# A change to a kernel

A Trainium2 kernel in raw Bass. Each change is traced through the code before it is run; then its result is given, and at the end why.

## The inputs

From the reference program:

~~~python
D_MODEL = 1024
BATCH = 1
SEQ = 512
DEPTH = 1
GRID_W = 64
CTX_LEN = 256
EPS = 1e-6
NA_HEADS = 8
HEAD_DIM = 64
NA_WIDTH = NA_HEADS * HEAD_DIM
NA_ROWS = 8
NA_COLS = 16
ROPE_THETA = 10000.0
SSD_HEADS = 8
SSD_HEAD_DIM = 64
SSD_WIDTH = SSD_HEADS * SSD_HEAD_DIM
SSD_GROUPS = 2
SSD_STATE = 128
SSD_CONV = 3
SSD_CHUNK = 128
GN = SSD_GROUPS * SSD_STATE
XBC_WIDTH = SSD_WIDTH + 2 * GN
MIX_WIDTH = NA_WIDTH + SSD_WIDTH
IN_WIDTH = 3 * NA_WIDTH + SSD_WIDTH + XBC_WIDTH + 2 * SSD_HEADS
D_FF = 2816
FFN_CONV = 3
N_MIXERS = 2
ATT_Q_HEADS = 16
ATT_KV_HEADS = 4
ATT_GROUP = ATT_Q_HEADS // ATT_KV_HEADS
ATT_HEAD_DIM = 64
WINDOW = 128
ATT_BLOCK = 128
REL_BUCKETS = 32
REL_MAX_DIST = 128
RET_HEADS = 4
RET_QK_DIM = D_MODEL // RET_HEADS
RET_V_DIM = 2 * RET_QK_DIM
RET_CHUNK = 128
ROPE_BASE = 10000.0
FFN_HIDDEN = -(-8 * D_MODEL // (3 * 256)) * 256
_drawn_inputs = setup_inputs
def setup_inputs(seed=0):
    out = dict(first_inputs(seed))
    for name, value in second_inputs(seed + 1).items():
        if name != "x":
            out[name + "_2"] = value
    return out
def setup_inputs(seed=0):
    import zlib
    import numpy as np
    out = dict(_drawn_inputs(seed))
    spreads = {}
    factors = {'ctx': 17.372,
     'rpb': 7.085,
     'ssd_conv_b': 8.0,
     'ssd_d': 8.0,
     'ffn_conv_b': 8.0,
     'att_sink_2': 8.0,
     'mix_norm_pre_2': 4.493,
     'mix_norm_post_2': 3.291,
     'ffn_norm_pre_2': 3.019,
     'ffn_norm_post_2': 4.415,
     'c_ctx': 5.075}
    for name, (base, spread) in spreads.items():
        noise = np.random.default_rng([zlib.crc32(name.encode()), seed]).standard_normal(out[name].shape)
        drawn = base * np.exp(spread * noise) if base else spread * noise
        out[name] = __import__('jax').numpy.asarray(drawn.astype(out[name].dtype))
    for name, factor in factors.items():
        out[name] = (out[name] * factor).astype(out[name].dtype)
    return out
~~~

## The kernel

This version passes the check below. Parts that the changes do not touch are left out, as marked.

~~~python
from contextlib import ExitStack
import concourse.bass as bass
import numpy as np
from concourse import mybir
ALU = mybir.AluOpType
ACT = mybir.ActivationFunctionType
F32 = mybir.dt.float32
F32R = mybir.dt.float32r
AX_X = mybir.AxisListType.X
P = 128
D = 1024
DC = D // P
S = 512
CTX = 256
ROWS = 8
# ... lines 16 to 18 left out
HEADS = 8
# ... lines 20 to 24 left out
BLK = 2048
# ... lines 26 to 37 left out
for _n, _w in [("norm1", 8), ("norm2", 8), ("final", 8), ("mixpre", 8), ("mixpost", 8), ("ffnpre", 8),
               ("ffnpost", 8), ("ssdnorm", 4), ("conv", 32), ("d", 4), ("fconv", 4 * FC), ("adab", 48),
               ("adab2", 48), ("cvec", 16), ("c2", 8), ("sink", 16), ("dtb", 16), ("alog", 16), ("relb", 16)]:
    PCOL[_n] = (_at, _w)
# ... lines 42 to 48 stand in the diff
ARENA = 28672
A_HCTX, A_ACC1, A_VT, A_VCT, A_XSCT, A_BCT = 0, 2048, 6144, 8192, 9216, 10240
A_KT, A_KCT, A_X, A_XST, A_BT, A_CT, A_COS, A_SIN, A_TMP = 10752, 12800, 13824, 17920, 19968, 20992, 22016, 22528, 23040
# ... lines 52 to 58 stand in the diff
A_OVER = 8192
A_ASIDE = {57: 0, 58: 4096, 90: 8192, 91: 12288}
class Chain:
# ... lines 62 to 67 left out
    def loop(self, i, per):
        self.turn, self.per, self.at = i * per, per, self.n
# ... lines 70 to 72 left out
def build(nc, T):
    es = ExitStack()
    with es:
# ... lines 76 to 79 left out
        ps = [es.enter_context(nc.psum_tensor(f"bank{i}", [P, 512], F32)) for i in range(8)]
# ... lines 81 to 91 left out
        ysq_buf = sb("y_squares", [P, S])
        wdt_hl = sb("w_dt_parts", [P, DC * 32], F32R)
# ... lines 94 to 96 left out
        over = sb("arena_rounded", [P, 16384], F32R)
        sb("arena_end", [P, ARENA - A_OVER - 16384])
        def view(tensor, at, *dims):
            v = tensor[:, at:at + int(np.prod(dims))]
            if len(dims) == 2:
                return v.rearrange("p (a b) -> p a b", b=dims[1])
            if len(dims) == 3:
                return v.rearrange("p (a b c) -> p a b c", b=dims[1], c=dims[2])
            return v
        def view4(tensor, at, a, b, c):
            return tensor[:, at:at + a * b * c].rearrange("p (a b c) -> p a b c", b=b, c=c)
        def A(at, *dims):
            return view(arena, at, *dims)
        def par_(name, rows=P):
            return par[0:rows, PCOL[name][0]:PCOL[name][0] + PCOL[name][1]]
        def con_(name):
            return con[:, CCOL[name][0]:CCOL[name][0] + CCOL[name][1]]
        ident, trif, trib, ones = con_("ident"), con_("trif"), con_("trib"), con_("ones")
# ... lines 115 to 124 left out
        neg_a = small[:, 368:384]
        neg_sink, sink_in, ctx_top = view(small, 256, 16), view(small, 272, 16), view(small, 288, 16)
        dtok = view(small, 520, 6, 32)
        cscol = view(small, 712, 2, 48)
        tmp48 = view(small, 808, 2, 48)
        wend = view(small, 904, 2, 48)
# ... lines 131 to 142 left out
        dve_ch = sem("dve_chain")
# ... lines 144 to 159 left out
        add_left, add_right, x_left, x_right, x_bias, x_root, x_inv, xn_left, xn_right = map(sem, (
            "add_left", "add_right", "x_left", "x_right", "x_bias", "x_root", "x_inv", "xn_left", "xn_right"))
        at1 = {n: sem(f"att1_{n}") for n in ("scores", "top", "nmax", "probs", "rinv", "norm", "ptr", "pt", "pv", "ohi", "olo")}
# ... lines 163 to 169 stand in the diff
        row_slot = [ada[:, 0:BLK], ada[:, BLK:], A(A_ACC1, BLK), A(A_ACC1 + BLK, BLK)]
        X, XR, HC = A(A_X, DC, S), A(A_XR, DC, S), A(A_HCTX, DC, CTX)
        row1, row2 = A(A_ROW1, 1024), A(A_ROW2, 1024)
        HID = A(A_HID, FC, S)
        q1, kT, kcT, vcT = A(A_QT, 4, S), A(A_KT, 4, S), A(A_KCT, 4, CTX), A(A_VCT, 4, CTX)
        xsT, xscT, bT, bcT, cT, zT = (A(A_XST, 4, S), A(A_XSCT, 4, CTX), A(A_BT, 2, S), A(A_BCT, 2, CTX),
                                      A(A_CT, 2, S), A(A_ZT, 4, S))
        vkey, vctx, xtok, btok = A(A_VKEY, 8, 512), A(A_VCTX, 2, 512), A(A_XTOK, 6, 512), A(A_BTOK, 6, 256)
        cosT, sinT, tmp = A(A_COS, S), A(A_SIN, S), A(A_TMP, 4, 512)
        bias_tab = [ada[:, 0:BLK], ada[:, BLK:], A(A_BIAS2, BLK)]
        bias_w = [v.rearrange("p (r h c) -> p r h c", h=NA_HEADS, r=8) for v in bias_tab]
        dtraw, dt_col = arena[0:32, A_DTRAW:A_DTRAW + S + CTX], [view(ysq_buf, 96 * k, 6, 16) for k in range(4)]
# ... lines 182 to 185 left out
        def high_aside(act, b):
            act.wait_ge(raw_in[b % 2], 16 * (b // 2 + 1))
            nc.scalar.activation(aside[b][0], w_raw[b % 2][:], ACT.Copy).then_inc(hi_done, 1)
        def low_aside(pool, b):
            pool.wait_ge(hi_done, b + 1)
            for q in range(4):
                part = slice(q * 512, q * 512 + 512)
# ... lines 193 to 203 left out
        def high(act, b, off=0, used=None):
# ... lines 205 to 207 left out
            nc.scalar.activation(w_hi[b % 2][:], w_raw[b % 2][:], ACT.Copy).then_inc(hi_done, 1)
        def low(pool, b, off=0, used=None):
# ... lines 210 to 212 left out
            for q in range(4):
                part = slice(q * 512, q * 512 + 512)
                last = nc.gpsimd.tensor_tensor(w_lo[b % 2][:, part], w_raw[b % 2][:, part], w_hi[b % 2][:, part], ALU.subtract)
            last.then_inc(lo_done, 1)
        def chunk_products(b, ft, bank, k, first=0, final=DC - 1):
            hi, lo = (w[b % 2][:, :].rearrange("p (f k n) -> p f k n", f=2, k=DC) for w in (w_hi, w_lo))
# ... lines 219 to 221 left out
        def products(pe, b, ft, bank, off=0):
# ... lines 223 to 242 left out
        def down_products(pe, b, off, gslot, bank_free=None):
            pe.wait_ge(lo_done, b + 1 + off)
            hi, lo = (w[b % 2][:, :].rearrange("p (k f n) -> p k f n", k=2, f=DC) for w in (w_hi, w_lo))
# ... lines 246 to 264 left out
        def row_product(w, slot, k, t, h, start, stop):
            part, cols = slice(t * P, t * P + P), slice(512 * h, 512 * h + 512)
# ... lines 267 to 304 left out
        def mean(pe, r, buf, bank, n=S):
# ... lines 306 to 308 left out
                last = nc.tensor.matmul(ps[bank][:, t:t + 1], s[:, t * P:(t + 1) * P], con_("mean")[:, 0:1], start=True, stop=True)
# ... lines 310 to 313 left out
                nc.tensor.matmul(ps[bank][:, t:t + 1], buf[:, 2, t * P:(t + 1) * P], con_("mean")[:, 0:1], start=t == 0, stop=False)
# ... lines 315 to 317 left out
                last = nc.tensor.matmul(ps[bank][:, t:t + 1], buf[:, 1, t * P:(t + 1) * P], con_("mean")[:, 0:1], start=False, stop=t == 3)
# ... lines 319 to 323 left out
        def root(act, r, bank, n=S, eps="eps"):
# ... lines 325 to 329 left out
        def spread(pe, r, bank, n=S, of=None):
# ... lines 331 to 351 left out
        def normalise(dve, link, m, src, xn, hb, bank, gain, shift, aside=None):
# ... lines 353 to 398 left out
        NG = 16
        SCORE1, TURN1, WEIGH1 = (4, 5, 6, 0), (1, 2), (7, 3)
        prob1, pt1 = [A(at, 512) for at in A_PROB], [A(at, 4, 256) for at in A_PT]
        def attention1_pe(pe, turns):
# ... lines 403 to 417 left out
            def turn(G, odd):
# ... lines 419 to 424 left out
                for kb in range(4):
                    part = slice(kb * 128, (kb + 1) * 128)
                    last = nc.tensor.transpose(ps[TURN1[u % 2]][:, part], prob1[u % 4][:, part], ident)
                last.then_inc(s["ptr"], 1)
            def weigh(G):
# ... lines 430 to 435 left out
                for kb in range(4):
                    for odd in range(2):
                        head, half = slice(128 * j + 64 * odd, 128 * j + 64 * odd + 64), slice(128 * odd, 128 * odd + 128)
# ... lines 439 to 450 left out
        def out1(G):
            j, t = G // 4, G % 4
            hi, lo = (h[:, j:j + 1, :].rearrange("p a (r t c) -> p (a t) r c", r=ROWS, t=4)[:, t] for h in (h_hi, h_lo))
            return hi, lo, ps[WEIGH1[G % 2]][:, 0:128].rearrange("p (r c) -> p r c", r=ROWS)
        def attention1_act(act, turns):
# ... lines 456 to 463 left out
            def copy(G, odd):
# ... lines 465 to 470 left out
                nc.scalar.activation(pt1[G % 2][:, :, 128 * odd:128 * odd + 128],
                                     ps[TURN1[u % 2]][:, :].rearrange("p (k q) -> p k q", k=4), ACT.Copy).then_inc(s["pt"], 1)
            def out_high(G):
                act.wait_ge(s["pv"], G + 1)
                hi, lo, src = out1(G)
                nc.scalar.activation(hi, src, ACT.Copy).then_inc(s["ohi"], 1)
# ... lines 477 to 488 left out
        def attention1_dve(dve, turns):
            s = at1
            def top(G, odd):
                j, t, u = G // 4, G % 4, 2 * G + odd
                local = ps[SCORE1[u % 4]][:, 0:256].rearrange("p (r c) -> p r c", r=ROWS)
                col = slice(u % 16, u % 16 + 1)
                dve.wait_ge(s["scores"], u + 1)
                nc.vector.tensor_reduce(ctx_top[:, col], ps[SCORE1[u % 4]][:, 256:512], AX_X, ALU.min).then_inc(s["top"], 1)
                dve.wait_ge(s["top"], u + 1)
                nc.vector.tensor_tensor_reduce(out=local, in0=local, in1=bias_w[VARIANT[t]][:, :, 2 * j + odd, :], scale=-1.0,
                                               scalar=ctx_top[:, col], op0=ALU.add, op1=ALU.min,
                                               accum_out=neg_max[:, col]).then_inc(s["nmax"], 1)
# ... lines 501 to 504 left out
            def out_low(G):
                dve.wait_ge(s["ohi"], G + 1)
                hi, lo, src = out1(G)
                nc.vector.tensor_tensor(lo, src, hi, ALU.subtract).then_inc(s["olo"], 1)
            for G in turns:
# ... lines 510 to 517 left out
                if G in (7, 9, 11, 13):
# ... lines 519 to 523 left out
                    part = slice(q * 512, q * 512 + 512)
                    last = nc.vector.tensor_tensor(w_lo[1][:, part], w_raw[1][:, part], w_hi[1][:, part], ALU.subtract)
                    if q == 3:
# ... lines 527 to 532 stand in the diff
                pool.wait_ge(s["rinv"], u // 2 + 1)
                nc.gpsimd.tensor_scalar(prob1[u % 4], prob1[u % 4], row_inv[:, u % 16:u % 16 + 1], 1.0,
                                        ALU.mult, ALU.mult).then_inc(s["norm"], 1)
                if u in (9, 13, 17, 21):
# ... lines 537 to 540 left out
                    part = slice(q * 512, q * 512 + 512)
                    last = nc.gpsimd.tensor_tensor(w_lo[0][:, part], w_raw[0][:, part], w_hi[0][:, part], ALU.subtract)
                    if q == 3:
                        last.then_inc(lo_done, 1)
        NG = 16
# ... lines 546 to 550 left out
        def span2(G):
            g, t = G // 4, G % 4
            lo, hi = max(t - 1, 0), min(t + 1, 3) + 1
# ... lines 554 to 559 left out
        def attention2_pe(pe, ahead):
            s = at2
            def scores(G, hq):
                g, t, lo, hi = span2(G)
# ... lines 564 to 570 left out
            def turn(G, hq):
                g, t, lo, hi = span2(G)
# ... lines 573 to 577 left out
                for kb in range(hi - lo):
                    part = slice(kb * 128, (kb + 1) * 128)
                    last = nc.tensor.transpose(ps[hq][:, part], prob2[:, (4 * G + hq) % 8, part], ident)
                last.then_inc(s["ptr"], 1)
            def weigh(G):
                g, t, lo, hi = span2(G)
# ... lines 584 to 621 left out
        def pair_of(G, pair):
            at = 4 * (G % 4) + 2 * pair
            return slice(at, at + 2)
        def attention2_act(act, ahead):
            s = at2
            def exp(G, hq):
                g, t, lo, hi = span2(G)
# ... lines 629 to 635 left out
            def copy(G, hq):
                g, t, lo, hi = span2(G)
# ... lines 638 to 682 left out
        def attention2_dve(dve, link, ahead):
# ... lines 684 to 686 left out
            def top(G, hq):
                g, t, lo, hi = span2(G)
# ... lines 689 to 709 left out
            def copy(G):
                g, t, lo, hi = span2(G)
# ... lines 712 to 751 left out
        def attention2_pool(pool):
            s = at2
            for G in range(NG):
                g, t, lo, hi = span2(G)
                for hq in range(4):
                    if hq % 2 == 0:
                        pool.wait_ge(s["rinv"], 2 * G + hq // 2 + 1)
                    u, w = 4 * G + hq, 128 * (hi - lo)
                    nc.gpsimd.tensor_scalar(prob2[:, u % 8, 0:w], prob2[:, u % 8, 0:w], row_inv[:, u % 16:u % 16 + 1], 1.0,
                                            ALU.mult, ALU.mult).then_inc(s["norm"], 1)
                if G in (8, 9, 10, 11):
                    if G == 8:
                        pool.wait_ge(hi_done, B_O + 2)
                    part = slice((G - 8) * 512, (G - 8) * 512 + 512)
                    last = nc.gpsimd.tensor_tensor(w_lo[0][:, part], w_raw[0][:, part], w_hi[0][:, part], ALU.subtract)
                    if G == 11:
                        last.then_inc(lo_done, 1)
        hin = A(A_HIN, 8, 512)
# ... lines 770 to 778 stand in the diff
        AFTER = [[None, 0, 1, 2, 3], [None, 3, 2, 1, 0]]
        tri = [trif, trib]
        def heads(v):
            return v.rearrange("p (h q) -> p h q", h=8)
        def groups(v):
            return v.rearrange("p (g e) i -> p g e i", g=2)
        def chunk_of(v, c):
            return v[:, :, c * 128:(c + 1) * 128]
        def ssd_pool():
            pool = nc.gpsimd
            pool.wait_ge(sd["wend"], 3)
            for n in range(10):
                d, c = n % 2, ORDER[n % 2][n // 2]
                if n >= 2:
                    pool.wait_ge(sd["st"], n - 1)
                w = wend[:, d, c * 8:(c + 1) * 8].unsqueeze(2).to_broadcast([P, 8, 64])
# ... lines 795 to 807 stand in the diff
                    y_gate(pool, c - 1)
            y_gate(pool, 3)
        def y_gate(pool, c):
            pool.wait_ge(sd["yf"], c + 1)
            nc.gpsimd.tensor_tensor(chunk_of(xsT, c), chunk_of(xsT, c), chunk_of(zT, c), ALU.mult).then_inc(sd["yz"], 1)
        def ssd_pe(pe):
# ... lines 814 to 822 left out
            def sums(c):
                if c:
                    pe.wait_ge(sd["cb"], 2 * c)
                for g in range(2):
                    last = nc.tensor.matmul(ps[0][:, g * 128:(g + 1) * 128], chunk_of(bT, c)[:, g], chunk_of(cT, c)[:, g],
# ... lines 828 to 852 stand in the diff
                    pe.wait_ge(sd["cbf"], 2 * c + d + 1)
                    for h in range(HEADS):
                        out, cols = head_out(h)
                        last = nc.tensor.matmul(out, x_dt[u][:, cols], decay[u][:, h, :], start=False, stop=d == 1 and h >= 6)
                last.then_inc(sd["y"], 1)
            def y_mean(c):
                pe.wait_ge(sd["sq"], c + 1)
                for f in range(4):
# ... lines 861 to 879 stand in the diff
            outputs(3)
            y_mean(2)
            lead_half(2)
            y_mean(3)
            lead_half(3)
        def y_spread(pe):
            pe.wait_ge(sd["root"], 2)
            for t in range(4):
# ... lines 888 to 908 stand in the diff
            y_squares(act, 2)
            y_squares(act, 3)
            act.wait_ge(sd["mean"], 4)
            nc.scalar.activation(y_root, ps[7][:, 0:4], ACT.Sqrt, bias=con_("eps")).then_inc(sd["root"], 1)
            for hp in range(4):
                act.wait_ge(sd["yn"], hp + 1)
                nc.scalar.activation(h_hi[:, 4 + hp, :], xsT[:, hp, :], ACT.Copy).then_inc(sd["hi"], 1)
        def y_squares(act, c):
            act.wait_ge(sd["yz"], c + 1)
            if c:
                act.wait_ge(sd["mean"], c)
            nc.scalar.activation(y_sq, chunk_of(xsT, c), ACT.Square).then_inc(sd["sq"], 1)
        def ssd_dve(dve, link):
            for n in range(10):
                d, k, c = n % 2, n // 2, ORDER[n % 2][n // 2]
                new = state0[:, d, :] if k == 0 else hin[:, 4 * d + AFTER[d][k], :]
                if k:
                    old = state0[:, d, :] if k == 1 else hin[:, 4 * d + AFTER[d][k - 1], :]
                    dec = cdec[:, c * 16 + 8 * d:c * 16 + 8 * d + 8].unsqueeze(2).to_broadcast([P, 8, 64])
                    dve.wait_ge(sd["stf"], n - 1)
                    link(nc.vector.tensor_tensor(heads(new), heads(old), dec, ALU.mult))
                dve.wait_ge(sd["st"], n + 1)
                if k:
                    nc.vector.tensor_tensor(new, new, ps[5 + d][:, :], ALU.add).then_inc(sd["stf"], 1)
# ... lines 933 to 960 stand in the diff
                dve.wait_ge(sd["y"], c + 1)
                for f in range(4):
                    dst = xsT[:, f, c * 128:(c + 1) * 128]
# ... lines 964 to 980 stand in the diff
            dve.wait_ge(sd["root"], 3)
            for hp in range(5):
                if hp < 4:
                    nc.vector.scalar_tensor_tensor(out=xsT[:, hp, :], in0=xsT[:, hp, :], scalar=par_("ssdnorm")[:, hp:hp + 1],
                                                   in1=ps[7][:, :], op0=ALU.mult, op1=ALU.mult).then_inc(sd["yn"], 1)
                if hp:
                    dve.wait_ge(sd["hi"], hp)
                    nc.vector.tensor_tensor(h_lo[:, 3 + hp, :], xsT[:, hp - 1, :], h_hi[:, 3 + hp, :], ALU.subtract)\
                        .then_inc(sd["lo"], 1)
        @block.sync
        def _(sp):
# ... lines 992 to 1007 left out
            sp.dma_start(arena[:, A_COS:A_COS + 1024], T["cs"]).then_inc(cs_in, 16)
# ... lines 1009 to 1123 left out
        def _(pe):
# ... lines 1125 to 1146 left out
            def ctx_product(n, off=0):
                hi, lo = (w[(n // 2) % 2][:, :].rearrange("p (f k n) -> p f k n", f=2, k=DC) for w in (w_hi, w_lo))
# ... lines 1149 to 1209 left out
            def turn_dt():
                pe.wait_ge(dt_act, 1)
                pe.wait_ge(ctx_free, N_CTX)
                for c in range(6):
                    last = nc.tensor.matmul(ps[4][:, 16 * c:16 * c + 16], dtraw[:, c * 128:(c + 1) * 128], con_("sumtwo")[0:32, :], start=True, stop=True)
                last.then_inc(sd["tr"], 1)
            def dt_sums():
                pe.wait_ge(sd["tok"], 1)
# ... lines 1218 to 1223 stand in the diff
                    turn_group(k)
                if n == 15:
                    dt_products()
# ... lines 1227 to 1232 left out
            pe.wait_ge(sd["wend"], 2)
# ... lines 1234 to 1315 left out
                last = nc.tensor.matmul(ps[4][:, 4 + t:5 + t], SQF[:, 2, t * P:(t + 1) * P], con_("mean")[:, 0:1], start=True, stop=True)
# ... lines 1317 to 1339 left out
            for j in range(4):
                pe.wait_ge(xrt_out, (5, 6, 8, 8)[j])
                for f in range(4):
                    at = 4 * (j % 2) + f
# ... lines 1344 to 1445 left out
        def _(act):
# ... lines 1447 to 1472 left out
            for c in range(DC):
                nc.scalar.activation(hc_hi[:, c, :], HC[:, c, :], ACT.Identity, bias=mod1[:, c, 1:2], scale=gain1[:, c, 1:2]).then_inc(hctx_high, 1)
                act.wait_ge(hctx_high, 2 * c + 1)
                nc.scalar.activation(HC[:, c, :], HC[:, c, :], ACT.Identity, bias=mod1[:, c, 1:2],
                                     scale=gain1[:, c, 1:2]).then_inc(hctx_high, 1)
            taps = 0
            for n, (kind, j) in enumerate(KINDS):
# ... lines 1480 to 1486 left out
                if kind in ("xs", "b", "c"):
# ... lines 1488 to 1491 left out
                    for dst, src, buf, made, summed in todo:
# ... lines 1493 to 1496 left out
                        nc.scalar.activation(buf, src, ACT.Identity, bias=conv[:, 3, m:m + 1],
                                             scale=conv[:, 1, m:m + 1]).then_inc(tap_done, 1)
# ... lines 1499 to 1507 left out
                if kind == "z" and j == 0:
                    act.wait_ge(dt_done, 1)
                    nc.scalar.activation(dtraw[:, 0:S], ps[6][0:32, :], ACT.Copy)
                    nc.scalar.activation(dtraw[:, S:], ps[7][0:32, 0:CTX], ACT.Copy).then_inc(dt_act, 1)
                if kind == "z" and j == 1:
                    nc.scalar.activation(neg_a, par_("alog"), ACT.Exp).then_inc(dt_act, 1)
                    act.wait_ge(dt_dve, 1)
                    nc.scalar.activation(dt_col[1], dt_col[1], ACT.Exp).then_inc(dt_act, 1)
# ... lines 1516 to 1523 left out
                if kind == "q":
# ... lines 1525 to 1527 left out
                    for q in range(4):
                        to, of = slice(32 * q, 32 * q + 32), slice(32 * (q ^ 1), 32 * (q ^ 1) + 32)
                        last = nc.scalar.activation(tmp[to, 2 + j % 2, :], ps[n % 4][of, :], ACT.Copy)
                    last.then_inc(rot_done, 1)
                for k in TR_AFTER.get(n, ()):
# ... lines 1533 to 1535 left out
                    nc.scalar.activation(TR[k][1], ps[6 + k % 2][:, :], ACT.Copy).then_inc(tr_out, 1)
                if n % 2 and n < 23:
                    high(act, n // 2 + 2)
                if 5 <= n < 8:
                    load_ada(act, T["ada1"][2 * n + 2], 2 * n + 2)
# ... lines 1541 to 1546 stand in the diff
            attention1_act(act, range(2, 4))
            high(act, B_OUT + 1)
            attention1_act(act, range(4, NG + 2))
            ssd_act(act)
            def gate(b0, f0, conv_taps, u, i=0):
# ... lines 1552 to 1554 left out
                if conv_taps:
                    j = 2 * i + u
                    nc.scalar.activation(buf, bank[:, :], ACT.Identity, bias=fconv[:, 3, bass.ds(j, 1)],
                                         scale=fconv[:, 1, bass.ds(j, 1)]).then_inc(tap_done, 1)
# ... lines 1559 to 1563 left out
            def glu(b0, f0, conv_taps, n):
# ... lines 1565 to 1568 left out
                for t in range(2):
                    act.wait_ge(low_chunks_read, n)
                    nc.scalar.activation(h_hi[:, 2 * t:2 * t + 2, :], HID[:, 2 * t:2 * t + 2, :], ACT.Copy).then_inc(g_hi, 1)
                gate(b0, f0, conv_taps, 21)
            def hidden_high(chunk, slot):
                nc.scalar.activation(h_hi[:, slot:slot + 2, :], HID[:, chunk, :], ACT.Copy).then_inc(g_hi, 1)
# ... lines 1575 to 1690 left out
            def x_statistic(t):
# ... lines 1692 to 1695 left out
                nc.scalar.activation(x_inverse[:, t:t + 1], x_part[:, 2 * t:2 * t + 1], ACT.Sqrt, bias=x_mean[:, t:t + 1],
                                     scale=1.0 / D).then_inc(x_root, 1)
# ... lines 1698 to 1724 left out
        def _(dve):
            link = Chain(dve, dve_ch)
            def add_ada1(c):
                s = c % 2
                dve.wait_ge(ada_in[s], 16 * (c // 2 - 3))
                for f in range(2):
                    at, src = 2 * (c - 8) + f, ada[:, s * BLK + f * D:s * BLK + (f + 1) * D]
# ... lines 1732 to 1765 left out
            for c in range(DC):
                dve.wait_ge(aff_done, c + 1)
                nc.vector.tensor_tensor(h_lo[:, c, :], HB1[:, c % 2, :], h_hi[:, c, :], ALU.subtract).then_inc(h_low, 1)
                if c == 1:
                    dve.wait_ge(scale_out, 2)
                    nc.vector.tensor_tensor(HC, HC, ps[5][:, 0:CTX].unsqueeze(1).to_broadcast([P, DC, CTX]), ALU.mult).then_inc(hctx_scaled, 1)
# ... lines 1772 to 1775 left out
            for c in range(0, DC, 2):
                dve.wait_ge(hctx_high, 2 * c + 4)
                nc.vector.tensor_tensor(hc_lo[:, c:c + 2, :], HC[:, c:c + 2, :], hc_hi[:, c:c + 2, :], ALU.subtract).then_inc(hctx_low, 1)
            dve.wait_ge(wdt_h, 1)
            nc.vector.tensor_tensor(wdt_parts[:, :, 16:32], wdt[:].rearrange("p (k n) -> p k n", k=DC), wdt_parts[:, :, 0:16], ALU.subtract).then_inc(wdt_ready, 1)
            dve.wait_ge(con2_in, 16)
            dve.wait_ge(cs_in, 16)
            def rope(src, dst, scale, turned=None):
# ... lines 1784 to 1786 left out
                if turned is None:
# ... lines 1788 to 1792 left out
                    nc.vector.tensor_tensor(dst, tmp[:, 0, :], tmp[:, 1, :], ALU.add).then_inc(tile_free, 1)
# ... lines 1794 to 1797 left out
                nc.vector.tensor_tensor(dst.rearrange("p (t r c) -> p r t c", t=4, r=ROWS), one, two, ALU.add).then_inc(tile_free, 1)
            def dt_step(j):
                r = dt_col
                if j == 0:
# ... lines 1802 to 1806 left out
                    nc.vector.tensor_scalar(r[2], r[1], 1.0, None, ALU.add).then_inc(dt_dve, 1)
                    dve.wait_ge(dt_dve, 2)
                    link(nc.vector.tensor_scalar(r[3], r[2], -1.0, None, ALU.add))
                    nc.vector.tensor_tensor(r[1], r[1], r[3], ALU.subtract).then_inc(dt_dve, 1)
                elif j == 1:
                    dve.wait_ge(dt_dve, 3)
                    dve.wait_ge(dt_act, 4)
                    link(nc.vector.tensor_scalar(neg_a, neg_a, -1.0, None, ALU.mult))
                    link(nc.vector.reciprocal(r[2], r[2]))
# ... lines 1816 to 1825 stand in the diff
                        last = nc.vector.tensor_tensor(tmp48[:, d, :].rearrange("p (c h) -> p c h", c=6), tot[:, d],
                                                       cscol[:, d, :].rearrange("p (c h) -> p c h", c=6), ALU.subtract)
                    last.then_inc(sd["col"], 1)
            taps = 0
            for n, (kind, j) in enumerate(KINDS):
                if kind == "z":
                    dt_step(j)
                    continue
                bank, cbank = ps[n % 4], ps[4 + n % 2][:, 0:CTX]
# ... lines 1835 to 1859 left out
                if n == 3:
                    dve.wait_ge(brow_done, 1)
                    nc.vector.tensor_tensor(brow, ps[7][0:16, :], negrow, ALU.add).then_inc(brow_sb, 1)
# ... lines 1863 to 1871 left out
                if n == 20:
                    dve.wait_ge(sd["wend"], 2)
# ... lines 1874 to 1876 left out
                    last.then_inc(sd["wend"], 1)
# ... lines 1878 to 1880 left out
            dve.wait_ge(sd["wend"], 3)
# ... lines 1882 to 1884 left out
            def add_output(n):
                dve.wait_ge(half_used, 2 * B_OUT + n + 1)
                nc.vector.scalar_tensor_tensor(out=XR[:, n, :], in0=ps[n % 4][:, :], scalar=modb[:, n:n + 1], in1=XR[:, n, :],
                                               op0=ALU.mult, op1=ALU.add).then_inc(tile_free, 1)
# ... lines 1889 to 1986 left out
            def add_row(q, t, post):
# ... lines 1988 to 1995 left out
                for h in range(2):
                    half = slice(512 * h, 512 * h + 512)
# ... lines 1998 to 2000 left out
                nc.vector.tensor_tensor(XRT[:, t, 512:D], XRT[:, t, 512:D], turn_sum[:, t % 2, 512:D], ALU.add).then_inc(add_right, 1)
            def right_square(t):
                dve.wait_ge(add_right, t + 1)
                right = XRT[:, t, 512:D]
                nc.vector.tensor_tensor_reduce(out=turn_sum[:, t % 2, 512:D], in0=right, in1=right, scale=1.0, scalar=0.0, op0=ALU.mult,
                                               op1=ALU.add, accum_out=x_part[:, 2 * t + 1:2 * t + 2]).then_inc(x_right, 1)
                dve.wait_ge(x_right, t + 1)
                nc.vector.tensor_scalar(x_mean[:, t:t + 1], x_part[:, 2 * t + 1:2 * t + 2], 1.0 / D, EPS, ALU.mult, ALU.add).then_inc(x_bias, 1)
# ... lines 2009 to 2021 left out
            for c in range(DC):
                dve.wait_ge(aff_done, 24 + c + 1)
                nc.vector.tensor_tensor(h_lo[:, c, :], HB2[:, c % 2, :], h_hi[:, c, :], ALU.subtract).then_inc(h_low, 1)
# ... lines 2025 to 2044 left out
def t5_bucket(rel):
# ... lines 2046 to 2048 left out
    nf = np.maximum(n, 1).astype(np.float32)
    ratio = np.log(nf / np.float32(exact)) / np.float32(np.log(MAX_DIST / exact))
    large = np.minimum(exact + (ratio * np.float32(nb - exact)).astype(np.int32), nb - 1)
    return np.where(rel > 0, nb, 0) + np.where(n < exact, n, large)
def constants():
    i = np.arange(P)
    f32 = np.float32
    trif = (i[:, None] <= i[None, :]).astype(f32)
# ... lines 2057 to 2063 stand in the diff
        start = np.clip(qc - NA_COLS // 2, 0, 64 - NA_COLS)
        kc = KEY_COL[t] + np.arange(32)
        window[VARIANT[t]] = (kc[None] >= start[:, None]) & (kc[None] < start[:, None] + NA_COLS)
    tok = np.arange(S)
    freqs = f32(10000.0) ** (-np.arange(16, dtype=f32) / f32(16))
    ang = np.concatenate([(tok // 64).astype(f32)[:, None] * freqs, (tok % 64).astype(f32)[:, None] * freqs], axis=1)
    cos, sin = np.cos(ang).T.astype(f32), np.sin(ang).T.astype(f32)
    cs = np.concatenate([np.tile(cos, (4, 1)), np.concatenate([-sin, sin, -sin, sin])], axis=1)
    rel = np.arange(512) - 255
# ... lines 2073 to 2077 left out
def kernel(**inputs):
# ... lines 2079 to 2081 left out
    def cols(v):
# ... lines 2083 to 2122 left out
    for name, v in p.items():
        at, n = PCOL[name]
# ... lines 2125 to 2128 left out
    con, inside, cs, con2 = constants()
# ... lines 2130 to 2144 left out
~~~

## The check

Each version is built for the chip and then run in the instruction-level simulator with its race detector on. The run must end, and the outputs must be finite and agree with the reference within bounds. A version can fail by a data race, a semaphore race, a deadlock, NaN or inf, wrong values, a read of memory that it has not written, or a refusal by the build. The simulator fills memory that was never written with NaN and refuses most reads of bytes that still belong to an earlier tile.

## Change 1, to the kernel above

~~~diff
--- before.py
+++ after.py
@@ -42,7 +42,8 @@
     _at += _w
 NPAR = _at
 CCOL, _at = {}, 0
-for _n, _w in [("ident", 128), ("trif", 128), ("trib", 128), ("ones", 128), ("mean", 128), ("mean512", 128), ("eps", 1), ("epseps", 1), ("sumtwo", 16)]:
+for _n, _w in [("ident", 128), ("trif", 128), ("trib", 128), ("ones", 128), ("mean", 128), ("mean512", 128), ("eps", 1), ("epseps", 1), ("sumtwo", 16),
+               ("rowhead", 8), ("rowlow", 1), ("rowchunk", 4)]:
     CCOL[_n] = (_at, _w)
     _at += _w
 NCON = _at
@@ -52,7 +53,7 @@
 A_QT, A_BIAS2, A_ZT, A_CON2, A_HCH = 13824, 15872, 25088, 17920, 13824
 A_VCTX, A_VKEY, A_DTRAW, A_XTOK, A_BTOK, A_ROW1 = 0, 2048, 1024, 6144, 27136, 27136
 A_PROB, A_PT = [9216, 9728, 10240, 1024], [23552, 22016]
-A_HIN, A_XW, A_STATE, A_XDT, A_CS, A_CB, A_E = 2048, [23040, 24576], 1024, 0, 10240, 14336, 22016
+A_HIN, A_XW, A_STATE, A_XDT, A_CS, A_CB, A_ROWS, A_ROWSEL = 2048, [23040, 24576], 1024, 0, 10240, 14336, 15360, 17408
 A_XR, A_HID, A_ROW2, A_T, A_SQ = 0, 4096, 15360, 21504, 23552
 A2_PT, A2_BIAS, A2_Q, A2_K, A2_PROB = 2048, 5120, 8192, 16384, 20480
 A_PROW, A_TURN, A_XN, A_JUNK, A_XRT = 0, 2048, 16384, 20480, 24576
@@ -163,7 +164,7 @@
         at2 = {n: sem(f"att2_{n}") for n in ("scores", "nmax", "probs", "sinkin", "sinke", "rinv", "norm",
                                               "ptr", "pt_act", "pt_dve", "pv", "ohi", "olo")}
         sd = {n: sem(f"ssd_{n}") for n in ("tr", "tok", "cs", "col", "wend", "xw", "st", "stf", "cb", "cbf", "bc",
-                                           "diff", "dmin", "dexp", "e", "bcf", "m", "y", "yf", "yz", "sq", "mean", "root", "yn", "hi", "lo")}
+                                           "diff", "dmin", "dexp", "z", "t", "m", "y", "yf", "yz", "sq", "mean", "root", "yn", "hi", "lo")}
         brow_dram = nc.dram_tensor("bias_rows", (16, 512), F32, kind="Internal").ap()
         copies_dram = nc.dram_tensor("bias_copies", (16, P, 512), F32, kind="Internal").ap()
         block = es.enter_context(nc.Block())
@@ -527,6 +528,10 @@
                         last.then_inc(lo_done, 1)
                 if G >= 4:
                     out_low(G - 4)
+                if G in (NG + 1, NG + 2):
+                    d = G - NG - 1
+                    nc.vector.tensor_tensor(rows_of[:, d], row_parts[:, 128 * d:128 * d + 128].unsqueeze(1).to_broadcast([P, 8, 128]),
+                                            con_("rowhead").unsqueeze(2).to_broadcast([P, 8, 128]), ALU.mult).then_inc(sd["diff"], 1)
         def attention1_pool(pool):
             s = at1
             for u in range(2 * NG):
@@ -770,9 +775,11 @@
         state0, xw = A(A_STATE, 2, 512), [A(at, 512) for at in A_XW]
         decay = [view(ada, 1024 * u, 8, 128) for u in range(4)]
         x_dt = [A(A_XDT + 512 * u, 512) for u in range(4)]
-        c_exp = [A(A_CS + 1024 * u, 8, 128) for u in range(4)]
+        carry = [A(A_CS + 512 * n, 512) for n in range(8)]
+        ecum = tmp48
+        row_parts, dt_rep = ysq_buf[:, 0:256], [view(ysq_buf, 256 + 128 * d, 4, 4, 8) for d in range(2)]
+        rows_of, row_sel = view(over, A_ROWS - A_OVER, 2, 8, 128), view(over, A_ROWSEL - A_OVER, 4, 128)
         cbm = [A(A_CB + 512 * u, 4, 128) for u in range(2)]
-        ex = [A(A_E + 1024 * u, 8, 128) for u in range(2)]
         y_root = small[:, 1004:1008]
         y_sq = ysq_buf[:, :].rearrange("p (f n) -> p f n", f=4)
         ORDER = [[4, 5, 0, 1, 2], [5, 4, 3, 2, 1]]
@@ -795,13 +802,10 @@
                 nc.gpsimd.tensor_tensor(heads(xw[d]), heads(xtok[:, c, :]), w, ALU.mult).then_inc(sd["xw"], 1)
             for n in range(8):
                 c, d = n // 2, n % 2
-                pool.wait_ge(sd["e"], n + 1)
                 if n == 0:
                     pool.wait_ge(at1["pv"], NG)
                 if n >= 4:
                     pool.wait_ge(sd["y"], c - 1)
-                cfac = chunk_of(cT, c).unsqueeze(2).to_broadcast([P, 2, 4, 128])
-                nc.gpsimd.tensor_tensor(groups(c_exp[n % 4]), groups(ex[d]), cfac, ALU.mult).then_inc(sd["bcf"], 1)
                 dtc = dtok[:, c, 8 * d:8 * d + 8].unsqueeze(2).to_broadcast([P, 8, 64])
                 nc.gpsimd.tensor_tensor(heads(x_dt[n % 4]), heads(xtok[:, c, :]), dtc, ALU.mult).then_inc(sd["m"], 1)
                 if n >= 3 and d == 1:
@@ -828,25 +832,31 @@
                                             start=True, stop=True)
                 last.then_inc(sd["cb"], 1)
                 for d in range(2):
-                    n = 2 * c + d
-                    if n >= 2:
-                        pe.wait_ge(sd["diff"], n - 1)
-                    for h in range(HEADS):
-                        col = dtok[:, c, 16 + 8 * d + h:17 + 8 * d + h]
-                        last = nc.tensor.matmul(ps[1 + 2 * d + h // 4][:, (h % 4) * 128:(h % 4 + 1) * 128],
-                                                col.to_broadcast([P, P]), tri[d], start=True, stop=True)
-                    last.then_inc(sd["bc"], 1)
+                    for half in range(2):
+                        m = 4 * c + 2 * d + half
+                        if m >= 3:
+                            pe.wait_ge(sd["dmin"], m - 2)
+                        last = nc.tensor.matmul(ps[1 + m % 3][:, :], row_sel[:, c, :],
+                                                rows_of[:, d, 4 * half:4 * half + 4, :].rearrange("p h i -> p (h i)"), start=True, stop=True)
+                        last.then_inc(sd["bc"], 1)
+            def carried(c):
+                for d in range(2):
+                    if c:
+                        pe.wait_ge(sd["t"], 2 * c + d - 1)
+                    for g in range(2):
+                        last = nc.tensor.matmul(ps[4 + 3 * d][:, g * 256:(g + 1) * 256], chunk_of(cT, c)[:, g], hin[:, 4 * d + c, g * 256:(g + 1) * 256],
+                                                start=True, stop=True)
+                    last.then_inc(sd["z"], 1)
             def outputs(c):
                 if c >= 2:
                     pe.wait_ge(sd["yf"], c - 1)
                 def head_out(h):
                     return ps[5 + c % 2][64 * (h % 2):64 * (h % 2) + 64, h // 2 * 128:(h // 2 + 1) * 128], slice(h * 64, h * 64 + 64)
                 for d in range(2):
-                    u = 2 * (c % 2) + d
-                    pe.wait_ge(sd["bcf"], 2 * c + d + 1)
-                    for h in range(HEADS):
-                        out, cols = head_out(h)
-                        nc.tensor.matmul(out, hin[:, 4 * d + c, cols], c_exp[u][:, h, :], start=d == 0 and h < 2, stop=False)
+                    pe.wait_ge(sd["t"], 2 * c + d + 1)
+                    for f in range(4):
+                        part = slice(f * 128, (f + 1) * 128)
+                        nc.tensor.matmul(ps[5 + c % 2][:, part], carry[2 * c + d][:, part], ident, start=d == 0 and f == 0, stop=False)
                 for d in range(2):
                     u = 2 * (c % 2) + d
                     pe.wait_ge(sd["m"], 2 * c + d + 1)
@@ -861,19 +871,22 @@
                     last = nc.tensor.matmul(ps[7][:, c:c + 1], y_sq[:, f, :], con_("mean512")[:, 0:1], start=f == 0, stop=f == 3)
                 last.then_inc(sd["mean"], 1)
             pe.wait_ge(at1["olo"], NG)
+            pe.wait_ge(sd["diff"], 3)
             sums(0)
             pe.wait_ge(sd["stf"], 10)
+            carried(0)
             def lead_half(k):
                 for n in range(4):
                     chunk_products(B_OUT + n // 2, n % 2, ps[n], k)
             for c in range(3):
+                carried(c + 1)
                 sums(c + 1)
                 outputs(c)
+            pe.wait_ge(sd["t"], 8)
             y_mean(0)
             pe.wait_ge(lo_done, B_OUT + 2)
             pe.wait_ge(sd["cb"], 8)
-            pe.wait_ge(sd["e"], 8)
-            pe.wait_ge(sd["diff"], 8)
+            pe.wait_ge(sd["dmin"], 16)
             lead_half(0)
             y_mean(1)
             lead_half(1)
@@ -888,21 +901,21 @@
                 last = nc.tensor.matmul(ps[7][:, t * P:(t + 1) * P], y_root[:, t:t + 1].to_broadcast([P, P]), ident, start=True, stop=True)
             last.then_inc(sd["root"], 1)
         def ssd_act(act):
-            for n in range(9):
-                if n < 8:
-                    c, d = n // 2, n % 2
-                    act.wait_ge(sd["bc"], n + 1)
-                    if n >= 2:
-                        act.wait_ge(sd["bcf"], n - 1)
-                    for half in range(2):
-                        last = nc.scalar.activation(ex[d][:, 4 * half:4 * half + 4, :].rearrange("p a b -> p (a b)"),
-                                                    ps[1 + 2 * d + half][:, :], ACT.Exp)
-                    last.then_inc(sd["e"], 1)
-                if n:
-                    act.wait_ge(sd["diff"], n)
-                    nc.scalar.activation(decay[(n - 1) % 4], decay[(n - 1) % 4], ACT.Relu, scale=-1.0).then_inc(sd["dmin"], 1)
-                    act.wait_ge(sd["dmin"], n)
-                    nc.scalar.activation(decay[(n - 1) % 4], decay[(n - 1) % 4], ACT.Exp, scale=-1.0).then_inc(sd["dexp"], 1)
+            nc.scalar.activation(row_sel, con_("rowchunk").unsqueeze(2).to_broadcast([P, 4, 128]), ACT.Copy).then_inc(sd["diff"], 1)
+            for n in range(1, 9):
+                c, d = (n - 1) // 2, (n - 1) % 2
+                if n >= 5:
+                    act.wait_ge(sd["y"], c - 1)
+                for half in range(2):
+                    m = 2 * n - 2 + half
+                    act.wait_ge(sd["bc"], m + 1)
+                    for h in range(4):
+                        at = c * 8 + 4 * half + h
+                        last = nc.scalar.activation(decay[(n - 1) % 4][:, 4 * half + h, :], ps[1 + m % 3][:, h * 128:(h + 1) * 128], ACT.Relu,
+                                                    scale=-1.0, bias=cscol[:, d, at:at + 1])
+                    last.then_inc(sd["dmin"], 1)
+                act.wait_ge(sd["dmin"], 2 * n)
+                nc.scalar.activation(decay[(n - 1) % 4], decay[(n - 1) % 4], ACT.Exp, scale=-1.0).then_inc(sd["dexp"], 1)
                 if n >= 6 and n % 2 == 0:
                     y_squares(act, n // 2 - 3)
             sqrt_table()
@@ -933,28 +946,24 @@
                 else:
                     nc.vector.tensor_copy(new, ps[5 + d][:, :]).then_inc(sd["stf"], 1)
             dve.wait_ge(sd["stf"], 10)
-            def exponents(n):
+            def masked(c):
+                dve.wait_ge(sd["cb"], 2 * c + 1)
+                if c >= 2:
+                    dve.wait_ge(sd["cbf"], 2 * c - 2)
+                for e in range(2):
+                    last = nc.vector.tensor_tensor(cbm[c % 2][:, 2 * e:2 * e + 2, :],
+                                                   ps[0][:, 0:256].rearrange("p (g i) -> p g i", g=2),
+                                                   tri[e].unsqueeze(1).to_broadcast([P, 2, 128]), ALU.mult)
+                last.then_inc(sd["cb"], 1)
+            def carry_out(n):
                 c, d = n // 2, n % 2
-                if d == 0:
-                    dve.wait_ge(sd["cb"], 2 * c + 1)
-                    if c >= 2:
-                        dve.wait_ge(sd["cbf"], n - 2)
-                    for e in range(2):
-                        last = nc.vector.tensor_tensor(cbm[c % 2][:, 2 * e:2 * e + 2, :],
-                                                       ps[0][:, 0:256].rearrange("p (g i) -> p g i", g=2),
-                                                       tri[e].unsqueeze(1).to_broadcast([P, 2, 128]), ALU.mult)
-                    last.then_inc(sd["cb"], 1)
-                dve.wait_ge(sd["e"], n + 1)
-                if n >= 4:
-                    dve.wait_ge(sd["y"], c - 1)
-                for half in range(2):
-                    col = cscol[:, d, c * 8 + 4 * half:c * 8 + 4 * half + 4].unsqueeze(2).to_broadcast([P, 4, 128])
-                    last = nc.vector.tensor_tensor(decay[n % 4][:, 4 * half:4 * half + 4, :],
-                                                   ps[1 + 2 * d + half][:, :].rearrange("p (h i) -> p h i", h=4), col, ALU.subtract)
-                last.then_inc(sd["diff"], 1)
+                dve.wait_ge(sd["z"], n + 1)
+                nc.vector.tensor_tensor(heads(carry[n]), heads(ps[4 + 3 * d][:, :]),
+                                        ecum[:, d, c * 8:c * 8 + 8].unsqueeze(2).to_broadcast([P, 8, 64]), ALU.mult).then_inc(sd["t"], 1)
             def factors(n):
                 c, d = n // 2, n % 2
                 dve.wait_ge(sd["dexp"], n + 1)
+                dve.wait_ge(sd["cb"], 2 * c + 2)
                 cb = cbm[c % 2][:, 2 * d:2 * d + 2, :].unsqueeze(2).to_broadcast([P, 2, 4, 128])
                 nc.vector.tensor_tensor(groups(decay[n % 4]), groups(decay[n % 4]), cb, ALU.mult).then_inc(sd["cbf"], 1)
             def y_out(c):
@@ -964,17 +973,19 @@
                     last = nc.vector.scalar_tensor_tensor(out=dst, in0=dst, scalar=par_("d")[:, f:f + 1],
                                                           in1=ps[5 + c % 2][:, f * 128:(f + 1) * 128], op0=ALU.mult, op1=ALU.add)
                 last.then_inc(sd["yf"], 1)
-            exponents(0)
-            for n in range(8):
-                if n % 2:
-                    factors(n)
-                    if n < 7:
-                        exponents(n + 1)
-                    if n >= 3:
-                        y_out(n // 2 - 1)
-                else:
-                    exponents(n + 1)
-                    factors(n)
+            masked(0)
+            carry_out(0)
+            carry_out(1)
+            for c in range(4):
+                factors(2 * c)
+                if c < 3:
+                    carry_out(2 * c + 2)
+                factors(2 * c + 1)
+                if c < 3:
+                    masked(c + 1)
+                    carry_out(2 * c + 3)
+                if c:
+                    y_out(c - 1)
             y_out(3)
             dve.wait_ge(sd["root"], 1)
             nc.vector.reciprocal(y_root, y_root).then_inc(sd["root"], 1)
@@ -1218,6 +1229,11 @@
                 nc.tensor.matmul(ps[5][:, 0:48], trif, dtok[:, :, 16:24], start=True, stop=True)
                 nc.tensor.matmul(ps[5][:, 48:96], trib, dtok[:, :, 24:32], start=True, stop=True)
                 nc.tensor.matmul(ps[5][:, 96:192], ones, dtok[:, :, 16:32], start=True, stop=True).then_inc(sd["cs"], 1)
+                for d in range(2):
+                    for c in range(4):
+                        col = dt_rep[d][:, c].rearrange("p r h -> p (r h)")
+                        last = nc.tensor.matmul(ps[5][32 * c:32 * c + 32, 192 + 128 * d:320 + 128 * d], col, tri[d], start=True, stop=True)
+                last.then_inc(sd["cs"], 1)
             for n in range(4, 22):
                 w_in_tile(n, ctx=n < N_CTX)
                 for k in TR_AFTER.get(n, ()):
@@ -1541,6 +1557,8 @@
                 if kind == "q" and j == 0:
                     act.wait_ge(sd["col"], 1)
                     nc.scalar.activation(wend, tmp48, ACT.Exp).then_inc(sd["wend"], 1)
+                    act.wait_ge(sd["wend"], 1)
+                    nc.scalar.activation(ecum, cscol, ACT.Exp)
                     nc.scalar.activation(cdec[:, :], ps[5][:, 96:192], ACT.Exp).then_inc(sd["wend"], 1)
                 if kind == "q" and j == 2:
                     attention1_act(act, range(1))
@@ -1816,10 +1834,15 @@
                     link(nc.vector.tensor_tensor(r[1], r[1], r[2], ALU.mult))
                     link(nc.vector.tensor_tensor(r[3], r[3], r[1], ALU.add))
                     link(nc.vector.scalar_tensor_tensor(out=dtok[:, :, 0:16], in0=r[0], scalar=0.0, in1=r[3], op0=ALU.max, op1=ALU.add))
-                    nc.vector.tensor_tensor(dtok[:, :, 16:32], dtok[:, :, 0:16], neg_a.unsqueeze(1).to_broadcast([P, 6, 16]), ALU.mult)\
-                        .then_inc(sd["tok"], 1)
+                    link(nc.vector.tensor_tensor(dtok[:, :, 16:32], dtok[:, :, 0:16], neg_a.unsqueeze(1).to_broadcast([P, 6, 16]), ALU.mult))
+                    for d in range(2):
+                        last = nc.vector.tensor_copy(dt_rep[d], dtok[:, 0:4, 16 + 8 * d:24 + 8 * d].unsqueeze(2).to_broadcast([P, 4, 4, 8]))
+                    last.then_inc(sd["tok"], 1)
                 elif j == 2:
-                    dve.wait_ge(sd["cs"], 1)
+                    dve.wait_ge(sd["cs"], 2)
+                    link(nc.vector.tensor_copy(wdt_hl[:, :], ps[5][:, 192:448]))
+                    link(nc.vector.scalar_tensor_tensor(out=row_parts, in0=wdt_hl[:, :], scalar=con_("rowlow"), in1=ps[5][:, 192:448],
+                                                        op0=ALU.mult, op1=ALU.add))
                     link(nc.vector.tensor_copy(cscol, ps[5][:, 0:96].rearrange("p (d m) -> p d m", d=2)))
                     tot = ps[5][:, 96:192].rearrange("p (c d h) -> p d c h", c=6, d=2)
                     for d in range(2):
@@ -2057,7 +2080,9 @@
     con = np.concatenate([np.eye(P, dtype=f32), trif, np.ascontiguousarray(trif.T), np.ones((P, P), f32),
                           np.full((P, P), 1.0 / D, f32), np.full((P, P), 1.0 / 512, f32),
                           np.full((P, 1), EPS, f32), np.full((P, 1), EPS * EPS, f32),
-                          (i[:, None] % 16 == np.arange(16)[None, :]).astype(f32)], axis=1)
+                          (i[:, None] % 16 == np.arange(16)[None, :]).astype(f32),
+                          (i[:, None] % 8 == np.arange(8)[None, :]).astype(f32), -(i[:, None] % 16 >= 8).astype(f32),
+                          ((i[:, None] // 32 == np.arange(4)[None, :]) & (i[:, None] % 32 < 16)).astype(f32)], axis=1)
     window = np.zeros((3, 16, 32), bool)
     for t in range(4):
         qc = 16 * t + np.arange(16)
~~~

### Trace

1. Hunks in order.
- `CCOL`: three constants added, 13 columns.
- Addresses: `A_E` goes; `A_ROWS` 15360 and `A_ROWSEL` 17408 arrive.
- Semaphores: `e`, `bcf` become `z`, `t`.
- `attention1_dve`: writes `rows_of` at G = 17, 18, incrementing `diff`.
- Views: `carry`, `ecum`, `row_parts`, `dt_rep`, `rows_of`, `row_sel` replace `c_exp`, `ex`.
- `ssd_pool`: waits on `e` and the `c_exp` product go.
- `ssd_pe`: row sums into banks 1 to 3, `carried` into banks 4 and 7, identity products in `outputs`, new waits before `lead_half`.
- `ssd_act`: `row_sel`, then Relu from PSUM with a bias, then Exp.
- `ssd_dve`: `masked`, `carry_out`, a new order.
- `dt_sums`: eight products into bank 5, columns 192:448, `cs` reaches 2.
- ACT at q 0: `ecum`. `dt_step`: `dt_rep`, `row_parts`. `constants`: the 13 columns.

2. Constants. Widths 8, 1, 4 match the concatenation order. `-(i[:, None] % 16 >= 8).astype(f32)` negates after the cast, shape [128,1]. The order agrees with `CCOL`.

3. `dt_rep` occupies columns 256:512 of `ysq_buf`; `dt_col` occupies 0:384, so `dt_rep[0]` covers the end of r[2] and r[3]. Their last printed reader is the linked operation making `dtok[:, :, 0:16]`, and the next `dtok` product is linked too, so the copies follow completed reads. Shapes: [P,4,1,8] broadcast to [P,4,4,8]. PE reads after `pe.wait_ge(sd["tok"], 1)`.

4. Bank 5 products. Each has M = 32 at output partitions 32c (0, 32, 64, 96) and N = 128. The Trainium skill allows a column tile to start at 0/32/64/96. Does `start=True` harm columns 0:192? It clears bits of bank × quadrant, not data, and nothing accumulates onto these sums later. All 128 partitions of 192:448 are written, so no stale partition is read. DVE waits `cs` 2, the last of two PE increments.

5. `row_parts`. `wdt_hl` is [P,256], the width copied. Its older readers on PE are the dt products; ACT waits `dt_done`, and DVE reaches j 2 only past `dt_act` 4. The copy rounds x to hi; the next linked operation gives x on replicas 0 and 2 and x − hi on 1 and 3. It has one PSUM input. `row_parts` (0:256) misses `dt_rep`. Later `rows_of` rounds x to the same hi, and `rowchunk` takes replicas 0 and 1 of chunk c, so the product is hi + lo of head h, broadcast to all partitions. That is the old row sum.

6. `ecum` is `tmp48`. ACT waits `wend` 1, its own read of `tmp48`, before overwriting, and `cscol` is complete through `col`. `ecum` precedes the `wend` 2 increment on ACT, and DVE waits `wend` 2 at n 20. Whether lines 1874 to 1876 touch `tmp48` is left out.

7. `rows_of` covers 15360 to 17408: `q1` ends at 15872 and `bias_tab[2]` runs 15872 to 17920. At G = 17 DVE has done `top(15, 1)`, which waited `scores` 32, so PE has finished with `q1`; the bias reader is DVE itself, its last use signalled through `nmax`. Since `out_low(G - 4)` must reach group 15, the turns run to 19 and include 17 and 18. `cbm` ends at 15360. `row2` also begins at 15360; its writers are left out.

8. `row_sel` (17408 to 17920) is written by ACT with no wait of its own. Can it hit a bias read still running? ACT has passed `attention1_act(act, range(4, NG + 2))`, in which each softmax exponential needs `neg_max`. The exact wait is in left-out lines, but `out_high` is printed: `act.wait_ge(s["pv"], G + 1)`, and a weighted sum of group 15 follows its probabilities. `diff` totals three and PE waits for three, so the order of the two engines' increments is immaterial.

9. Pool lost `sd["e"]`. What did it order? `x_dt[2]` and `x_dt[3]` lie at 1024 to 2048, exactly `state0`. Formerly `e` 3 implied `stf` 10. Now n = 2 has only earlier waits. The last of the first loop, n = 9, waits `st` 8. State product 7 reuses bank 6, which DVE reads for n = 5, so it must follow `stf` 6; that wait is among left-out lines. DVE reads `state0` only at n = 2 and 3, ahead of `stf` 6. The remaining chain uses `hin`. `x_dt[0]` over `vctx` keeps `at1["pv"]`. `x_dt` for n ≥ 4 keeps `y`.

10. Row sums. m = 0, 1, 2 fill banks 1, 2, 3; m = 3 waits `dmin` 1, bank 1 read. m = 7 waits 5, m = 15 waits 13; always m − 2, the count after reader m − 3. ACT increments once per half after four Relus, and `dmin` 2n precedes the in-place Exp. relu(col − row), then exp of its negative, equals the old pair. `decay` reuse at n = 5 waits `y` 1. First use of `ada` follows `bc` 1, behind `olo` NG.

11. `carried`. Bank 4 or 7 gets [token, channel] for both groups; the second `start=True` leaves the first half's data. c = 1 waits `t` 1 and 2, c = 3 waits 5 and 6: each is the previous evacuation of that bank. `carry[n]` fills 10240 to 14336, over keys, `prob1[2]` and the start of `q1`, all finished before `olo` NG. Bank 7's `y_mean` follows `t` 8.

12. `outputs`. `carry` as stationary with `ident` gives [channel, token], channel 128f + p, which is head 2f + p // 64, agreeing with `head_out`. Only f = 0, d = 0 clears the bank's bits; later columns overwrite then accumulate.

13. Deadlock by hand. PE: `sums(0)` (m = 3 needs `dmin` 1 from ACT n = 1), `carried(0)`, `carried(1)` after `t` 1, 2. DVE supplies `masked(0)` and both carries first. `outputs(0)` needs `cbf` 2; DVE gets there through `z` 3, already produced. Middle: `sums(2)` m = 11 needs `dmin` 9, ACT n = 5, needing `y` 1, earlier on PE. Last: `sums(3)` m = 15 needs `dmin` 13, n = 7, needing `y` 2 and the square of chunk 0, whose `yf` 1 DVE issues after `carry_out(5)`. `t` 8 needs `cb` 7, emitted at the head of `sums(3)`. ACT n = 8 then waits `mean` 1, which PE gives before `dmin` 16. No cycle.

14. Removed PE waits `e` 8 and `diff` 8 guarded banks 1 to 4; `dmin` 16 and `cb` 8 now cover banks 0 to 3 for `lead_half`. `y_sq` overwrites `row_parts` only after the `rows_of` products had read it, known through `diff`, `bc`, `y`.

15. No fault follows from printed lines. The riskiest access is Pool's `x_dt[2]` over `state0`, ordered by `pool.wait_ge(sd["st"], n - 1)` with the PSUM reuse behind it; second is the column tile at partition 96. A pass is forecast.

Verdict before the run: it passes the check (chance of passing: 75 in 100).

### Result

The version passed the check.

## Why change 1 passed

A near version failed with a data race:

~~~text
PsumBankConflict: PSUM bank conflict (core 0): DVE READ(bank5) and the earlier PE WRITE(bank5) both use PSUM bank 5, partitions 0-31, and nothing orders them: the earlier instruction is PE instruction #979 and engine DVE is only synchronized with PE instructions through #974.
Prior Instruction I-1880 :  PE Matmult out=[dt.float32@bank5_set+320:[[512, 32], [1, 128]]] in=[dt.float32@constants_set+256:[[799, 128], [1, 128]], dt.float32@y_squares_set+384:[[512, 128], [1, 32]]] start_tensor_calc=True stop_tensor_calc=True tile_size=(128, 32) tile_position=(0, 0) 
[cut]
~~~

From that version to this one:

~~~diff
--- before.py
+++ after.py
@@ -964,4 +964,5 @@
                 c, d = n // 2, n % 2
                 dve.wait_ge(sd["dexp"], n + 1)
+                dve.wait_ge(sd["cb"], 2 * c + 2)
                 cb = cbm[c % 2][:, 2 * d:2 * d + 2, :].unsqueeze(2).to_broadcast([P, 2, 4, 128])
                 nc.vector.tensor_tensor(groups(decay[n % 4]), groups(decay[n % 4]), cb, ALU.mult).then_inc(sd["cbf"], 1)
@@ -1839,5 +1840,8 @@
                     last.then_inc(sd["tok"], 1)
                 elif j == 2:
-                    dve.wait_ge(sd["cs"], 1)
+                    dve.wait_ge(sd["cs"], 2)
+                    link(nc.vector.tensor_copy(wdt_hl[:, :], ps[5][:, 192:448]))
+                    link(nc.vector.scalar_tensor_tensor(out=row_parts, in0=wdt_hl[:, :], scalar=con_("rowlow"), in1=ps[5][:, 192:448],
+                                                        op0=ALU.mult, op1=ALU.add))
                     link(nc.vector.tensor_copy(cscol, ps[5][:, 0:96].rearrange("p (d m) -> p d m", d=2)))
                     tot = ps[5][:, 96:192].rearrange("p (c d h) -> p d c h", c=6, d=2)
@@ -1846,8 +1850,4 @@
                                                        cscol[:, d, :].rearrange("p (c h) -> p c h", c=6), ALU.subtract)
                     last.then_inc(sd["col"], 1)
-                    dve.wait_ge(sd["cs"], 2)
-                    link(nc.vector.tensor_copy(wdt_hl[:, :], ps[5][:, 192:448]))
-                    link(nc.vector.scalar_tensor_tensor(out=row_parts, in0=wdt_hl[:, :], scalar=con_("rowlow"), in1=ps[5][:, 192:448],
-                                                        op0=ALU.mult, op1=ALU.add))
             taps = 0
             for n, (kind, j) in enumerate(KINDS):
~~~

The place that could most easily break is bank 5 in `dt_step(2)`. PE writes columns 0:192, increments `cs`, then runs eight more products into columns 192:448 before the second increment.

In the near version DVE waited only for `dve.wait_ge(sd["cs"], 1)`, then read columns 0:192 for `cscol` and the totals; `cs` 2 came after them. #974 fits the `ones` product that raises `cs` to 1. The named write starts at column 320 on partitions 0-31: the product with d = 1, c = 0, fifth after #974, hence #979. The DVE read is not printed; likely it is the `cscol` copy. Columns and values were disjoint, yet bank and quadrant were shared. The message applies that rule, and the Trainium skill's PSUM page states it: two engines on one bank × quadrant collide even at disjoint columns.

The passing version puts `dve.wait_ge(sd["cs"], 2)` ahead of every DVE read of bank 5 in that branch, so all eight products have completed. ACT's `cdec` read of bank 5 follows through `col`. Before the change nothing followed the `ones` product in `dt_sums`, so `cs` 1 was enough there.

The trace in hindsight. The forecast was right. Step 4 decided it: "DVE waits `cs` 2, the last of two PE increments". It raised `start=True` and stale partitions, though, not a collision at disjoint columns, which is what the near run hit. Step 1 does not list the added `dve.wait_ge(sd["cb"], 2 * c + 2)` in `factors`, and no later step tests it; removing it alone is not run. Steps 6, 7, 8 and 9 lean on left-out lines for `tmp48`, the `top` calls, the exponential's wait and the state product's wait. The pass finds no race in those places in the simulator; it says nothing about a chip.

To carry over. When products are added to a PSUM bank behind an existing increment, check that every other engine's read of that bank and quadrant waits for the last of them, or that PE waits for that read before it issues them, even where the columns are disjoint.
